# A change to a kernel

A Trainium2 kernel in Tile. Each change is traced through the code before it is run; then its result is given, and at the end why.

## The inputs

From the reference program:

~~~python
D_MODEL = 1024
BATCH = 1
SEQ = 256
DEPTH = 2
DEC_BATCH = 8
DEC_SEQ = 1
PAST_LEN = 1024
PAGE_SIZE = 128
HEAD_DIM = 64
ATT_WIDTH = D_MODEL // 2
N_HEADS = ATT_WIDTH // HEAD_DIM
N_KV = 2
HG = N_HEADS // N_KV
CMP_BLOCK = 32
CMP_STRIDE = 16
CMP_HID = 128
SLC_BLOCK = 64
N_SEL = 16
WINDOW = 512
Q_BLOCK = 128
FORCE_BONUS = 1e6
SSM_INNER = D_MODEL - ATT_WIDTH
SSM_HEAD_DIM = 64
SSM_HEADS = SSM_INNER // SSM_HEAD_DIM
SSM_GROUPS = 2
D_STATE = 64
SSM_CONV = 4
SSM_CHUNK = 128
CONV_DIM = SSM_INNER + 2 * SSM_GROUPS * D_STATE
D_FF = 2816
FFN_CONV = 3
IN_DIM = ATT_WIDTH + 6 * N_KV * HEAD_DIM + 3 * N_HEADS + SSM_INNER + CONV_DIM + SSM_HEADS
EPS = 1e-6
NEG = -1e30
BIG_POS = 2 ** 30
SCALE = HEAD_DIM ** -0.5
kernel_name = 'nsa_mamba2_hymba_convffn_decode_step'
_first_inputs = setup_inputs
_narrow_inputs = setup_inputs
~~~

The reference program's inputs, by name, type and shape:

~~~text
x_prompt: float32 [1, 256, 1024]
x_sample: float32 [8, 1, 1024]
cache_cmp_k: float32 [2, 80, 128, 2, 64]
cache_cmp_v: float32 [2, 80, 128, 2, 64]
cache_slc_k: float32 [2, 80, 128, 2, 64]
cache_slc_v: float32 [2, 80, 128, 2, 64]
state_win_k: float32 [2, 8, 512, 2, 64]
state_win_v: float32 [2, 8, 512, 2, 64]
state_ssm: float32 [2, 8, 8, 64, 64]
state_ssm_conv: float32 [2, 8, 3, 768]
state_ffn_conv: float32 [2, 8, 2, 2816]
page_table: int32 [8, 8]
c_prompt: float32 [1, 1024]
c_sample: float32 [8, 1024]
ada_w: float32 [2, 1024, 6144]
ada_b: float32 [2, 6144]
norm1_g: float32 [2, 1024]
norm2_g: float32 [2, 1024]
w_in: float32 [2, 1024, 2592]
cmpk_w1: float32 [2, 32, 64, 128]
cmpk_b1: float32 [2, 128]
cmpk_w2: float32 [2, 128, 64]
cmpv_w1: float32 [2, 32, 64, 128]
cmpv_b1: float32 [2, 128]
cmpv_w2: float32 [2, 128, 64]
ssm_conv_w: float32 [2, 4, 768]
ssm_conv_b: float32 [2, 768]
dt_bias: float32 [2, 8]
a_log: float32 [2, 8]
d_skip: float32 [2, 8]
ssm_norm_g: float32 [2, 512]
w_out: float32 [2, 1024, 1024]
ffn_w_up: float32 [2, 1024, 5632]
ffn_conv_w: float32 [2, 3, 2816]
ffn_conv_b: float32 [2, 2816]
ffn_w_down: float32 [2, 2816, 1024]
final_g: float32 [1024]
~~~

## The kernel

This version passes the check below. Parts that the changes do not touch are left out, as marked.

~~~python
from contextlib import ExitStack
import numpy as np
import concourse.bass as bass
import concourse.tile as tile
from concourse import mybir
from concourse._compat import with_exitstack
F32 = mybir.dt.float32
F32R = mybir.dt.float32r
I32 = mybir.dt.int32
AF = mybir.ActivationFunctionType
OP = mybir.AluOpType
AX = mybir.AxisListType
ET = mybir.EngineType
NL = 2
D = 1024
TP = 256
NS = 8
T = TP + NS
KC = 8
NFF = 22
PAST = 1024
NPG = 8
NPOOL = 80
NCMP = 63
EPS = 1e-6
TINY = 1.1754943508222875e-38
GELU_C = 0.7978845608028654
CONST_W = {}
from itertools import chain
ADA_BUFS = {"cmp": 3, "att": 2, "ffn": 4}
def _const_array():
    parts = []
    def add(name, a):
        a = np.asarray(a, np.float32)
        b = np.zeros((128, a.shape[1]), np.float32)
        b[:a.shape[0]] = a
        CONST_W[name] = (sum(x.shape[1] for x in parts), b.shape[1])
        parts.append(b)
    i = np.arange(128)
    slopes = 2.0 ** -(np.arange(8) + 1.0)
# ... lines 41 to 46 left out
    slope = np.where(live, slopes[h], 0.0)
    add("ident", np.eye(128))
    add("one", np.ones((128, 1)))
    tri = (i[:, None] <= i[None, :])
    add("tri", tri)
# ... lines 52 to 83 left out
    add("sum4", np.tile(np.eye(32), (4, 1)))
    add("iota", np.broadcast_to(np.arange(16.0), (128, 16)))
    return np.concatenate(parts, 1)
CONSTS = _const_array()
@with_exitstack
def decode_step(ctx, tc, I, O):
# ... lines 90 to 92 left out
        def __init__(self, name, engine):
            self.name, self.engine = name, engine
        def __getattr__(self, op):
            f = getattr(self.engine, op)
            def emit(*a, **k):
                ins = f(*a, **k)
                if self.name in pinned:
                    tc.keep_in_program_order(ins)
                return ins
            return emit
    V, S, G, PE = [Pinned(*z) for z in (("DVE", nc.vector), ("ACT", nc.scalar), ("POOL", nc.gpsimd), ("PE", nc.tensor))]
    P = ctx.enter_context(tc.tile_pool(name="sb", bufs=1))
    PS = ctx.enter_context(tc.tile_pool(name="ps", bufs=1, space=bass.MemoryType.PSUM))
# ... lines 106 to 108 left out
    def begin(name):
        c = tc.tile_pool(name=name, bufs=1, reuse_waits="tile")
        pools.append(c.__enter__())
        pools_names.append(name)
        return c
    def end(c):
        pools.pop()
        pools_names.pop()
        c.__exit__(None, None, None)
    def sb(shape, tag, bufs=1, dt=F32, pool=None):
        uid[0] += 1
        return (pool or P).tile([128] + list(shape), dt, tag=tag, bufs=bufs, name=f"{tag}_{uid[0]}")
    def ps(tag, bufs):
        uid[0] += 1
        return PS.tile([128, 512], F32, tag=tag, bufs=bufs, name=f"ps{tag}_{uid[0]}")
    def at():
        return ps("at", BANKS[0])
    def mm():
        return ps("mm", BANKS[1])
    def sx():
        return ps("at", BANKS[0])
    def fl():
        return ps("fl", 1)
    def s1(n=288):
        return sb([n], "s1", 6)
    def ph(shape, tag, bufs=1, dt=F32):
        return sb(shape, tag, bufs, dt, pools[-1])
    def small(shape, bufs=1, tag=None):
        return sb(shape, tag, bufs, F32, pools[-1])
# ... lines 138 to 140 left out
    K = {n: cst[:, o:o + w] for n, (o, w) in CONST_W.items()}
    ident, ones = K["ident"], K["one"].to_broadcast([128, 128])
    pt = P.tile([1, NS * NPG], I32, name="pt", tag="pt")
    load(pt, I["pt"])
    cT = s1()[:, :256].rearrange("p (a b) -> p a b", a=KC)
    load(cT, I["cT"])
    x = sb([KC, T], "x")
    th = s1()[:, :256].rearrange("p (a b) -> p a b", a=KC)
    S.activation(th, cT, AF.Tanh, scale=0.5)
    V.scalar_tensor_tensor(th, th, 1.0, cT, op0=OP.add, op1=OP.mult)
    cs = sb([KC, 32], "cs")
    V.tensor_scalar(cs, th, 0.5, None, op0=OP.mult)
    qz = sb([NS, 32], "qz")
    G.memset(qz, 0.0)
    def split(src, hi, lo):
        S.activation(hi, src, AF.Copy)
        V.tensor_tensor(lo, src, hi.bitcast(F32), op=OP.subtract)
    def wsplit(src):
        hi = sb([KC, 128], "whi", WB[0], F32R)
        lo = sb([KC, 128], "wlo", WB[1], F32R)
        split(src, hi, lo)
        return hi, lo
    def gemm8(out, w, a, a0=0, first=True, last=True, n=KC):
        whi, wlo = w
        ahi, alo = a
        for k in range(n):
            PE.matmul(out, whi[:, k, :], ahi[:, a0 + k, :], start=first and k == 0, stop=False)
            PE.matmul(out, whi[:, k, :], alo[:, a0 + k, :], start=False, stop=False)
            PE.matmul(out, wlo[:, k, :], ahi[:, a0 + k, :], start=False, stop=last and k == n - 1)
    def together(calls):
        for n, (out, w, a, start, stop) in enumerate(calls):
            if n == 0:
                PE.matmul(out, w, a, start=start, stop=stop)
                continue
            with tc.high_priority():
                tc.keep_in_program_order(PE.matmul(out, w, a, start=start, stop=stop))
    def rsqrt(m, y, t, ti):
        V.tensor_scalar(ti.bitcast(I32), m.bitcast(I32), 1, None, op0=OP.logical_shift_right)
        V.tensor_scalar(y.bitcast(I32), ti.bitcast(I32), -1.0, float(0x5F3759DF), op0=OP.mult, op1=OP.add)
        for _ in range(3):
            V.tensor_tensor(t, y, y, op=OP.mult)
            V.scalar_tensor_tensor(t, t, -0.5, m, op0=OP.mult, op1=OP.mult)
            V.scalar_tensor_tensor(y, t, 1.5, y, op0=OP.add, op1=OP.mult)
    rows = sb([384], "row")
    G.memset(rows, 1.0)
    def inv_roots(acc, n, scale):
        V.tensor_copy(rows[:n, :T], acc)
        o = at()
        for c in range(3):
            PE.matmul(o[:, n * c:n * c + n], rows[:n, 128 * c:128 * c + 128], ident[:n, :n], start=True, stop=True)
        m, y, t, ti = [sb([6], f"rs{i}")[:, :3 * n] for i in range(4)]
        V.tensor_scalar(m, o[:, :3 * n], scale, EPS, op0=OP.mult, op1=OP.add)
        rsqrt(m, y, t, ti)
        out = []
        for i in range(n):
            o = mm()[:, :T]
            for c in range(3):
                w = min(128, T - 128 * c)
                PE.matmul(o[:, 128 * c:128 * c + w], y[:w, n * c + i:n * c + i + 1].to_broadcast([w, 128]), ident[:w, :w],
                          start=True, stop=True)
            out.append(o)
        return out
    SUMS = []
    def square(k):
        sq = s1()[:, :T]
        S.activation(sq, x[:, k, :], AF.Square)
        if k == 0:
            SUMS.append(rows[:, :T])
            G.tensor_copy(SUMS[-1], sq)
        elif k < KC - 1:
            G.tensor_tensor(SUMS[-1], SUMS[-1], sq, op=OP.add)
        else:
            acc = at()[:1, :T]
            PE.matmul(acc, K["one"], SUMS[-1], start=True, stop=False)
            PE.matmul(acc, K["one"], sq, start=False, stop=True)
            SUMS[-1] = acc
    def norm(a, sh, hi, lo):
        rs, = inv_roots(SUMS[-1], 1, 1.0 / D)
        ts = sb([KC, NS], "ts", 1)
        V.tensor_tensor(ts, x[:, :, TP:], a[:, :, 1:9], op=OP.mult)
        V.tensor_tensor(ts, ts, rs[:, TP:].unsqueeze(1).to_broadcast([128, KC, NS]), op=OP.mult)
        V.tensor_tensor(ts, ts, sh[:, :, 1:9], op=OP.add)
        S.activation(hi[:, :, TP:], ts, AF.Copy)
        V.tensor_tensor(lo[:, :, TP:], ts, hi[:, :, TP:].bitcast(F32), op=OP.subtract)
        for k in range(KC):
            t = s1()[:, :TP]
            V.scalar_tensor_tensor(t, x[:, k, :TP], a[:, k, 0:1], rs[:, :TP], op0=OP.mult, op1=OP.mult)
            S.activation(hi[:, k, :TP], t, AF.Identity, bias=sh[:, k, 0:1])
            V.scalar_tensor_tensor(lo[:, k, :TP], t, sh[:, k, 0:1], hi[:, k, :TP].bitcast(F32), op0=OP.add,
                                   op1=OP.subtract)
    def residual(m, out, gate):
        V.scalar_tensor_tensor(x[:, m, :TP], out[:, :TP], gate[:, m, 0:1], x[:, m, :TP], op0=OP.mult, op1=OP.add)
        t = sb([NS], "rt", 2)
        V.tensor_tensor(t, out[:, TP:T], gate[:, m, 1:9], op=OP.mult)
        V.tensor_tensor(x[:, m, TP:], x[:, m, TP:], t, op=OP.add)
    def wtile(src):
        t = sb([KC, 128], "st", WB[2])
        load(t, src)
        return t
    def load_pages(dst, src, s, a0, n, p0=0, pn=NPG):
        _, ids = nc.values_load_multi_w_load_instructions(
            pt[0:1, s * NPG + p0:s * NPG + p0 + pn], engines=[ET.SP], min_val=0, max_val=NPOOL - 1,
            skip_runtime_bounds_check_because="page ids of the pool")
        for i, v in enumerate(ids):
            load(dst[:, i], src[bass.ds(v, 1), :, a0:a0 + n, :].rearrange("o p a f -> (o p) a f"))
    MOD = {}
    def run(gen):
        for _ in gen:
            pass
    def ada(l, js, wide=0):
        if l not in MOD:
            MOD[l] = sb([48, 9], "mod", 2)
            b = sb([48], "adab", 2)
            load(b, I["adab"][l])
            MOD[l, "b"] = b
        for j in js:
            acc = fl()[:, :256]
            for kk in range(0, KC, 2):
                two = []
                if wide:
                    t = ph([2, 4, 256], "cpg", wide)
                    two = [(kk, t[:, 0]), (kk + 1, t[:, 1])]
                for k in (kk, kk + 1):
                    name = pools_names[-1]
                    if not wide:
                        t = sb([4, 256], "ada", ADA_BUFS[name[:3]], F32, pools[-2] if name == "attn1" else pools[-1])
                        two.append((k, t))
                    load(two[k - kk][1], I["ada"][l, j, k])
                together([(acc[32 * g:32 * g + 32, :], cs[:, k, :], t[:, g, :], k == 1, k == KC - 2)
                          for k, t in reversed(two) for g in range(4)])
                yield
            m = sb([256], "adam", 1)
            S.activation(m, acc, AF.Copy)
            tr = fl()
            for i in range(2):
                PE.transpose(tr[:, i * 128:(i + 1) * 128], m[:, i * 128:(i + 1) * 128], ident)
            V.tensor_tensor(MOD[l][:, 8 * j:8 * j + 8, :].rearrange("p (g i) m -> p g i m", g=4),
                            tr[:, :256].rearrange("p (i g m) -> p g i m", i=2, g=4)[:, :, :, 0:9],
                            MOD[l, "b"][:, 8 * j:8 * j + 8].rearrange("p (g i) -> p g i", g=4)
                            .unsqueeze(3).to_broadcast([128, 4, 2, 9]), op=OP.add)
    def gain(l, j, ng):
        a = sb([KC, 9], "gain", 2)
        V.scalar_tensor_tensor(a, MOD[l][:, 8 * j:8 * j + 8, :], 1.0, ng.unsqueeze(2).to_broadcast([128, KC, 9]),
                               op0=OP.add, op1=OP.mult)
        return a
    PAR = {}
    def params(l):
# ... lines 288 to 292 left out
        for name, shape in PAR_SHAPES:
            n = int(np.prod(shape))
            v = t[:, o:o + n]
            o += n
            p[name] = v if len(shape) == 1 else v.rearrange(
                {2: "p (a b) -> p a b", 3: "p (a b c) -> p a b c"}[len(shape)],
                **dict(zip("ab", shape[:-1])))
# ... lines 300 to 308 left out
    def gelu2(u, n):
        for a in range(0, n, 252):
            b = min(n, a + 252)
            t = s1()[:, :b - a]
            S.activation(t, u[:, a:b], AF.Square)
            V.tensor_scalar(t, t, 0.044715, 1.0, op0=OP.mult, op1=OP.add)
            V.tensor_tensor(t, t, u[:, a:b], op=OP.mult)
            S.activation(t, t, AF.Tanh, scale=GELU_C)
            V.scalar_tensor_tensor(u[:, a:b], t, 1.0, u[:, a:b], op0=OP.add, op1=OP.mult)
    CMP = {}
    def compress(l, both, bufs):
# ... lines 320 to 323 left out
        W = {}
        def weights(kv):
            whi = ph([16, 128], f"cwh{kv * both}", 1, F32R)
            wlo = ph([16, 128], f"cwl{kv * both}", 1, F32R)
            for ab in range(2):
                split(wtile(I["cw1"][l, kv, :, 8 * ab:8 * ab + 8, :]), whi[:, 8 * ab:8 * ab + 8, :],
                      wlo[:, 8 * ab:8 * ab + 8, :])
            W[kv] = (whi, wlo)
        def pages(s, kv, n):
            t = ph([NPG, 2 if both else 1, 128], "cpg", bufs)
            load_pages(t[:, :, :n], I["cmpc"][l], s, kv, n)
            return t
        def unit(kv, sp, raws):
# ... lines 337 to 340 left out
            for jh in range(2):
# ... lines 342 to 348 left out
                for j in range(4):
                    for ab in range(2):
                        jj = ab * 8 + jh * 4 + j
                        a0 = 2 * ab
                        for w, d in ((whi, chi), (whi, clo), (wlo, chi)):
                            PE.matmul(o, w[:, jj, :], d[:, j, :, a0:a0 + 126], start=first,
                                      stop=(jh == 1 and j == 3 and ab == 1 and w is wlo))
                            first = False
            hid = ph([2, 126], "hid", 2)
            S.activation(hid, o, AF.Identity, bias=p["cb1"][:, kv:kv + 1])
# ... lines 359 to 374 left out
        late = None
        order = [(kv, sp) for sp in range(4) for kv in range(2)] if both else [(kv, sp) for kv in range(2) for sp in range(4)]
        for kv, sp in order:
            if kv not in W:
                weights(kv)
            if not both:
                raws = [pages(s, kv, 1)[:, :, 0, :] for s in (2 * sp, 2 * sp + 1)]
            elif kv == 0:
                pair = [pages(s, 0, 2) for s in (2 * sp, 2 * sp + 1)]
            if both:
# ... lines 385 to 391 left out
    def mtile(src, h, out=None):
        out = mm() if out is None else out
        gemm8(out[:, :T], wsplit(wtile(src)), h)
        return out
    def layer(l, A, pa, early, done, side, fill):
        p = PAR[l]
        def pha(shape, tag, bufs=1, dt=F32):
            return sb(shape, tag, bufs, dt, A)
# ... lines 400 to 404 left out
        for _ in range(GAP[l]):
            next(side, None)
        pb = begin(f"attn{l}") if early is None else None
        def slot(tag, shape, dt=F32):
            return sb(shape, tag, dict(whi=WB[0], wlo=WB[1], st=WB[2])[tag], dt)
        order = (0, 2, 4, 6, 1, 3, 5, 7)
        ring = []
        def fetch():
# ... lines 413 to 417 left out
            if i == 2:
                load(t, I["wst"][l, s])
                store(O["wst"][l, s], t)
                v = t.rearrange("p (a c f) -> p a c f", a=2, c=4)
                ring.append((v[:, 0], v[:, 1]))
            else:
                v = t.rearrange("p (c a f) -> p c a f", a=2, c=4)
                load_pages(v, I["slcc"][l], s, 0, 2, 4 * i, 4)
                ring.append((v[:, :, 0, :], v[:, :, 1, :]))
        first = iter(()) if early is None else early()
        w = sb([KC, 32], "st", WB[2])
        load(w, I["wgd"][l])
        o = mm()
        for k4 in range(0, KC, 4):
            for n in range(2):
                for c in range(4):
                    PE.matmul(o[32 * c:32 * c + 32, :T], w[:, k4 + c, :], h[n][:, k4 + c, :].bitcast(F32),
                              start=k4 == 0 and n == 0, stop=k4 > 0 and n == 1)
        S.activation(rows[:, :T], o[:, :T], AF.Copy)
        gdp = at()
        gdv = gdp[:, :96].rearrange("p (t c) -> p t c", t=3)
        for t in range(3):
            PE.matmul(gdv[:, t, :], rows[:, t * 128:(t + 1) * 128], K["sum4"], start=True, stop=True)
        gates = pha([3, 24], "gates", 1)
        S.activation(gates, gdv[:, :, :24], AF.Exp, scale=-1.0)
        V.tensor_scalar(gates, gates, 1.0, None, op0=OP.add)
        V.reciprocal(gates, gates)
        dt = pha([3, 8], "dt", 1)
        V.tensor_tensor(dt, gdv[:, :, 24:32], p["dtb"].unsqueeze(1).to_broadcast([128, 3, 8]), op=OP.add)
        mx, sz, sy, sa = [pha([3, 8], f"sp{i}") for i in range(4)]
        V.tensor_scalar(mx, dt, 0.0, None, op0=OP.max)
        V.scalar_tensor_tensor(sz, mx, -2.0, dt, op0=OP.mult, op1=OP.add)
        S.activation(sz, sz, AF.Exp)
        V.tensor_scalar(sy, sz, 2.0, None, op0=OP.add)
        V.reciprocal(sy, sy)
        V.tensor_tensor(sz, sz, sy, op=OP.mult)
        V.tensor_tensor(sy, sz, sz, op=OP.mult)
# ... lines 455 to 457 left out
        V.scalar_tensor_tensor(sa, sa, 1.0, sz, op0=OP.add, op1=OP.mult)
        V.scalar_tensor_tensor(dt, sa, 2.0, mx, op0=OP.mult, op1=OP.add)
        ea = pha([8], "ea")
        S.activation(ea, p["alog"], AF.Exp)
        dta = pha([3, 8], "dta", 1)
        V.scalar_tensor_tensor(dta, dt, -1.0, ea.unsqueeze(1).to_broadcast([128, 3, 8]), op0=OP.mult, op1=OP.mult)
        cst_in = pha([6, 32], "cstin", 1)
        load(cst_in, I["convst"][l])
        cout = pha([6, 35], "cout", 1)
        xc = pha([6, 288], "xc", 1)
        for m in range(6):
# ... lines 469 to 481 left out
            for k in range(1, 4):
                V.scalar_tensor_tensor(a, r[:, k:k + 288], p["convh"][:, m, k:k + 1], a, op0=OP.mult, op1=OP.add)
            t = s1()
            S.activation(t, a, AF.Tanh)
            V.scalar_tensor_tensor(xc[:, m, :], t, 1.0, a, op0=OP.add, op1=OP.mult)
        store(O["conv"][l], cout)
        zz = pha([4, T], "zz", 1)
        def gating():
            for m in range(4):
                split(wtile(I["win"][l, 16 + m]), *spare)
                o = mm()
                gemm8(o[:, :T], spare, h, n=4, last=False)
                yield
                gemm8(o[:, :T], [z[:, 4:] for z in spare], h, 4, first=False, n=4)
                t = s1()[:, :T]
                S.activation(t, o[:, :T], AF.Tanh, scale=0.5)
                V.scalar_tensor_tensor(zz[:, m, :], t, 1.0, o[:, :T], op0=OP.add, op1=OP.mult)
                yield
            outs.append(sb([KC, T], "hhi", 1, F32R))
            outs.append(sb([KC, T], "hlo", 1, F32R))
        q = pha([4, T], "q", 1)
        kv = pha([6, T], "kv", 1)
        for m in list(range(4, 10)) + list(range(4)):
# ... lines 505 to 511 left out
            if m < 4:
                S.activation(q[:, m, :], o[:, :T], AF.Copy, scale=0.125)
            else:
                S.activation(kv[:, m - 4, :], o[:, :T], AF.Copy)
        store(O["kv"][l], kv)
        vt = pha([2, 2, 128], "vt", 1)
        vn = pha([2, 128], "vn", 1)
        for b, m in ((0, 3), (1, 5)):
            o = at()
            for t in range(2):
                PE.transpose(o[:, t * 128:(t + 1) * 128], kv[:, m, t * 128:(t + 1) * 128], ident)
            PE.transpose(o[:8, 256:384], kv[:, m, TP:], ident)
            S.activation(vt[:, b], o[:, :256].rearrange("p (t f) -> p t f", t=2), AF.Copy)
            S.activation(vn[:8, b], o[:8, 256:384], AF.Copy)
# ... lines 526 to 530 left out
        def samples():
# ... lines 532 to 574 left out
            V.tensor_copy(imp, imp_p[:, :16])
            V.tensor_reduce(st4[:, 4:5], imp[:, 1:15], axis=AX.X, op=OP.min)
            pen = small([16], 1, "pen")
            V.memset(pen, 0.0)
# ... lines 579 to 584 left out
            pct = sx()
            PE.transpose(pct[:NCMP, :128], pcg, ident)
            pcT = small([128], 1, "pg")
            S.activation(pcT[:NCMP], pct[:NCMP, :128], AF.Copy)
            yield
            def base(i, sc):
                G.iota(sc, pattern=[[1, 512]], base=(-1024, -512, -512)[i], channel_multiplier=0,
                       allow_small_or_imprecise_dtypes=True)
                if i == 2:
                    V.tensor_scalar(sc, sc, K["slope"], None, op0=OP.mult)
                    return
                v = sc.rearrange("p (b k) -> p b k", k=64)
                V.scalar_tensor_tensor(v, v, K["slope"], pen[:, 8 * i:8 * i + 8].unsqueeze(2).to_broadcast([128, 8, 64]),
                                       op0=OP.mult, op1=OP.add)
            def scores(i, sc):
                o = sx()
                for n, s in enumerate(order):
                    c = s // 2
                    PE.matmul(o[32 * c:32 * c + 32, :], qz[:, s, :], ring[NS * i + n][0], start=s % 2 == 0, stop=s % 2 == 1)
                V.tensor_tensor(sc, sc, o, op=OP.add)
            def transposed(sc, pT):
                o = mm()
                for j in range(4):
                    PE.transpose(o[:, j * 128:(j + 1) * 128], sc[:, j * 128:(j + 1) * 128], ident)
                S.activation(pT, o.rearrange("p (a b) -> p a b", a=4), AF.Copy)
            def values(i, pT, out, cmp=False):
                Ov = mm()[:, :256].rearrange("p (s f) -> p s f", s=2)
                for sp in range(2):
                    if cmp:
                        for c in range(4):
                            rows = slice(32 * c, 32 * c + 32)
                            PE.matmul(Ov[rows, sp, :], pcT[:NCMP, rows], vc[:NCMP, 2 * c + sp, :], start=sp == 0, stop=False,
                                      skip_group_check=True)
                    for ch in range(4):
                        for c in range(4):
                            rows = slice(32 * c, 32 * c + 32)
                            PE.matmul(Ov[rows, sp, :], pT[:, ch, rows], ring[NS * i + 4 * sp + c][1][:, ch, :],
                                      start=sp == 0 and ch == 0 and not cmp, stop=sp == 1 and ch == 3, skip_group_check=True)
                    for c in range(4):
                        fetch()
                if out is None:
                    out = small([128], 1, "ov" + "s-w"[i])
                    V.tensor_scalar(out, Ov[:, 0, :], K["rmask"][:, 0:1], None, op0=OP.mult)
                else:
                    V.scalar_tensor_tensor(out, Ov[:, 0, :], K["rmask"][:, 0:1], out, op0=OP.mult, op1=OP.add)
                V.scalar_tensor_tensor(out, Ov[:, 1, :], K["rmask"][:, 1:2], out, op0=OP.mult, op1=OP.add)
# ... lines 631 to 635 left out
            for i in range(2):
# ... lines 637 to 643 left out
                if i == 0:
# ... lines 645 to 647 left out
                    V.tensor_tensor(sm[:, 4:5], sm[:, 2:3], sm[:, 3:4], op=OP.add)
                else:
                    V.tensor_scalar(sm[:, 5:6], sm[:, 0:1], -1.0, sm[:, 1:2], op0=OP.mult, op1=OP.min)
                    V.tensor_tensor(sm[:, 6:7], sm[:, 5:6], sm[:, 1:2], op=OP.subtract)
                    S.activation(sc, sc, AF.Exp, bias=sm[:, 5:6], accum_out=sm[:, 7:8])
# ... lines 653 to 696 left out
            o = sx()
            PE.transpose(o[:, :128], ov, ident)
            os_ = small([128], 1, "os_")
            S.activation(os_, o[:, :128], AF.Copy)
# ... lines 701 to 708 left out
        def blocks():
            hp = ph([2, 15, 2], "hp", 1)
            for b in range(2):
                raw = [wtile(I["cw1"][l, b, :, 8 * ab:8 * ab + 8, :]) for ab in range(2)]
                o = at()
                for g in range(2):
                    dup = s1()[:, :128]
                    G.tensor_copy(dup.rearrange("p (a d) -> p a d", a=2),
                                  ident[:, g * 64:g * 64 + 64].unsqueeze(1).to_broadcast([128, 2, 64]))
                    PE.matmul(o[:, g * 256:(g + 1) * 256], dup, kv[:, b, :TP], start=True, stop=True)
                kd = s1()[:, :272].rearrange("p (j n g) -> p j n g", j=8, g=2)
                G.memset(kd[:, :, 16, :], 0.0)
                for j2 in range(2):
                    S.activation(kd[64 * j2:64 * j2 + 64, :, :16, :], o[64 * j2:64 * j2 + 64].rearrange(
                        "p (g n j e) -> p e j n g", g=2, n=16, e=2)[:, j2], AF.Copy)
                yield
                acc = at()
                for ab in range(2):
                    for j in range(8):
                        c = 32 * (j % 4)
                        PE.matmul(acc[c:c + 32, :128], kd[:, j, ab:ab + 16, :].rearrange("p n g -> p (n g)"), raw[ab][:, j, :], start=ab == 0 and j < 4,
                                  stop=ab == 1 and j >= 4)
                part = s1()[:, :128]
                S.activation(part, acc[:, :128], AF.Copy)
                PE.matmul(acc[:, 128:160], part, K["sum4"], start=True, stop=True)
                S.activation(hp[:, b].rearrange("p n g -> p (n g)"), acc[:, 128:158], AF.Identity, bias=p["cb1"][:, b:b + 1])
                yield
            gelu2(hp.rearrange("p b n g -> p (b n g)"), 60)
            kvp = at()
            for g in range(2):
                PE.matmul(kvp[64 * g:64 * g + 64, :15], p["w2h"][:, 0, :], hp[:, 0, :, g], start=True, stop=True)
# ... lines 740 to 747 left out
            pp = ph([8, 2, 15], "pp", 1)
            o = at()
            for j in range(4):
                for t in range(2):
# ... lines 752 to 759 left out
            V.tensor_reduce(pmx, pv, axis=AX.X, op=OP.max)
            V.tensor_tensor(pv, pv, pmx.unsqueeze(2).to_broadcast([128, 16, 15]), op=OP.subtract)
            S.activation(pv, pv, AF.Exp)
            V.tensor_tensor(pp, pp, K["pmask"].rearrange("p (t n) -> p t n", t=2).unsqueeze(1).to_broadcast([128, 8, 2, 15]),
                            op=OP.mult)
            V.tensor_reduce(pmx, pv, axis=AX.X, op=OP.add)
            V.tensor_scalar(pmx, pmx, 1e-30, None, op0=OP.max)
            V.reciprocal(pmx, pmx)
            V.tensor_tensor(pmx.rearrange("p (h t) -> p h t", t=2), pmx.rearrange("p (h t) -> p h t", t=2),
                            gates[:, 0:2, 0:8].rearrange("p t h -> p h t"), op=OP.mult)
            V.tensor_tensor(pv, pv, pmx.unsqueeze(2).to_broadcast([128, 16, 15]), op=OP.mult)
            branch["p"], branch["v"] = pp, vcp
        def prompt():
            def scores(j, b, km):
                sc = ph([2, 3, 128], "psc", PSC)
                sm = small([2, 8], 2, "psm")
                o = [at() for _ in range(2)]
                for a, n in ((0, 128), (128, 256)):
                    for g in range(2):
# ... lines 779 to 800 left out
            def transposed(sc):
                out = []
                for g in range(2):
                    o = mm()
                    for a in range(3):
                        PE.transpose(o[:, a * 128:(a + 1) * 128], sc[:, g, a, :], ident)
                    out.append(ph([3, 128], "pT2", 2))
                    S.activation(out[g], o[:, :384].rearrange("p (a b) -> p a b", a=3), AF.Copy)
                return out
            def values(pT, acc, b):
                for a in range(2):
                    for g in range(2):
                        gs = slice(64 * g, 64 * g + 64)
                        PE.matmul(acc[gs, 128 * a:256], vt[:, b, a, gs], pT[g][:, 2 * a:2 + a, :], start=b == 0 and a == 0,
                                  stop=False)
            waiting, pT3 = [], None
            for i in range(8 + LAG):
                if pT3 is not None:
                    for g in range(2):
                        gs = slice(64 * g, 64 * g + 64)
                        PE.matmul(acc[gs, :], branch["v"][:15, gs], pT3[:15, g, :], start=False, stop=True)
                    split(acc, outs[0][:, j, :TP], outs[1][:, j, :TP])
                    pT3 = None
                if i < 8:
                    waiting.append(scores(i // 2, i % 2, (2, 4)[i % 2]))
                yield
                if i < LAG:
# ... lines 828 to 838 left out
                if b == 1:
                    run(blk)
                    run(gates_z)
                    o = at()
                    for z in range(4):
                        PE.transpose(o[:15, z * 128:(z + 1) * 128], branch["p"][:, 4 * (z // 2) + j, z % 2, :], ident)
                    pT3 = ph([2, 256], "pT3", 1)
                    S.activation(pT3[:15], o[:15].rearrange("p (g t) -> p g t", g=2), AF.Copy)
                yield
            for g in range(2):
                gs = slice(64 * g, 64 * g + 64)
                PE.matmul(acc[gs, :], branch["v"][:15, gs], pT3[:15, g, :], start=False, stop=True)
            split(acc, outs[0][:, j, :TP], outs[1][:, j, :TP])
        y = ph([4, T], "y", 1)
        spare = [slot(n, [KC, 128], F32R) for n in ("whi", "wlo")]
        outs = []
        def mb():
            return ps("at", BANKS[0])
        def space_prompt():
            csp = mb()
# ... lines 859 to 874 left out
            for c in range(2):
                o = mb()
                for m in range(4):
                    PE.transpose(o[:, m * 128:(m + 1) * 128], xc[:, m, c * 128:(c + 1) * 128], ident)
                yield
                V.tensor_tensor(xdt[:, c], o.rearrange("p (h e) -> p h e", h=8), dt[:, c, :].unsqueeze(2).to_broadcast([128, 8, 64]),
                                op=OP.mult)
            o = mb()
            for c in range(2):
                PE.transpose(o[:, c * 128:(c + 1) * 128], xc[:, 4, c * 128:(c + 1) * 128], ident)
            S.activation(bt, o[:, :256].rearrange("p (c l) -> p c l", c=2), AF.Copy)
            ee = cbee[:, 1]
            we = small([2, 8], 1, "we")
            dec = small([4], 1, "dec")
            LM = []
            for c in range(2):
                lm = slot(("whi", "wlo")[c], [8, 128])
                LM.append(lm)
                for hh in range(2):
                    o = mb()
                    for i in range(4):
                        PE.matmul(o[:, i * 128:(i + 1) * 128], dta[:, c, 4 * hh + i:4 * hh + i + 1].to_broadcast([128, 128]),
                                  K["tri"], start=True, stop=True)
                    for i in range(4):
# ... lines 899 to 908 left out
                    V.tensor_tensor(lm[:, 4 * hh:4 * hh + 4, :], lm[:, 4 * hh:4 * hh + 4, :],
                                    cb[:, hh, c, :].unsqueeze(1).to_broadcast([128, 4, 128]), op=OP.mult)
            S.activation(we, we, AF.Exp)
            for c in range(2):
                V.tensor_tensor(xw[:, c], xdt[:, c], we[:, c, :].unsqueeze(2).to_broadcast([128, 8, 64]), op=OP.mult)
            yield
            stp = mb()
# ... lines 916 to 921 left out
            hf = ph([4, 64], "hf", 1)
            V.tensor_tensor(hf, hs, dec.unsqueeze(2).to_broadcast([128, 4, 64]), op=OP.mult)
            V.tensor_tensor(hf, hf, stp[:, 256:512].rearrange("p (h e) -> p h e", h=4), op=OP.add)
            store(O["ssmp"][l], hf.rearrange("p h e -> p (h e)"))
# ... lines 926 to 944 left out
        def space_samples():
# ... lines 946 to 949 left out
            for i in range(2):
                PE.transpose(o[:8, i * 8:(i + 1) * 8], dd[:8, 8 * i:8 * i + 8], ident[:8, :8])
            ddT = small([16], 1, "ddT")
            S.activation(ddT[:8], o[:8, :16], AF.Copy)
            o = mb()
            for m in range(4):
                sel = s1()[:8, :128]
                G.tensor_copy(sel.rearrange("p (a d) -> p a d", a=2),
                              ident[:8, 2 * m:2 * m + 2].unsqueeze(2).to_broadcast([8, 2, 64]))
                PE.matmul(o[:, m * 16:(m + 1) * 16], sel, ddT[:8, :16], start=True, stop=True)
            dtx = small([4, NS], 1, "dtx")
# ... lines 961 to 966 left out
            for i in range(2):
                PE.transpose(o[:8, i * 128:(i + 1) * 128], xc[:, 4 + i, 259::4], ident)
            bc = small([2, 128], 1, "bc")
            S.activation(bc[:8], o[:8, :256].rearrange("p (b n) -> p b n", b=2), AF.Copy)
            ys = small([4, NS], 1, "ys")
            bds = [ph([1024], "mam", 2) for _ in range(2)]
            for g in range(2):
                V.tensor_tensor(bds[g][:8].rearrange("p (b s n) -> p b s n", b=2, s=NS),
                                bc[:8, :, 64 * g:64 * g + 64].unsqueeze(2).to_broadcast([8, 2, NS, 64]),
                                ident[:8, :8].unsqueeze(1).unsqueeze(3).to_broadcast([8, 2, NS, 64]), op=OP.mult)
            for g in range(2):
                yield
                h0 = slot("st", [2, NS, 64])
                load(h0, I["ssm"][l, :, 2 * g:2 * g + 2])
                G.tensor_tensor(h0, h0, dec_s[:, 2 * g:2 * g + 2, :].unsqueeze(3).to_broadcast([128, 2, NS, 64]), op=OP.mult)
                u = slot("st", [2, NS, 64])
                for b in range(2):
                    o = mb()
                    PE.matmul(o, ones[:8, :], bds[g][:8, 512 * b:512 * b + 512], start=True, stop=True)
                    yield
                    ov_ = o.rearrange("p (s n) -> p s n", s=NS)
                    for i in range(2):
                        if b == 0:
                            V.tensor_tensor(u[:, i], dtx[:, 2 * g + i, :].unsqueeze(2).to_broadcast([128, NS, 64]), ov_,
                                            op=OP.mult)
                        else:
                            V.tensor_tensor(u[:, i], h0[:, i], ov_, op=OP.mult)
                    if b == 0:
# ... lines 995 to 998 left out
        def gate():
            run(gates_z)
            acc = at()[:2, :T]
            for g in range(2):
                for i in range(2):
# ... lines 1004 to 1007 left out
                    V.scalar_tensor_tensor(y[:, m, :], y[:, m, :], 0.5, zz[:, m, :], op0=OP.mult, op1=OP.mult)
                    sq = s1()[:, :T]
                    S.activation(sq, y[:, m, :], AF.Square)
                    PE.matmul(acc, K["two"][:, 2 * g:2 * g + 2], sq, start=m == 0, stop=m == 3)
            yield
            roots = inv_roots(acc, 2, 1.0 / 256)
            yield
            for g in range(2):
# ... lines 1016 to 1020 left out
            for m in range(KC):
# ... lines 1022 to 1026 left out
                split(w, hi, lo)
                o = mm()
                gemm8(o[:, :T], (hi, lo), outs, 4, n=4)
                residual(m, o, mod[:, 16:24, :])
# ... lines 1031 to 1043 left out
        for m in range(KC):
# ... lines 1045 to 1047 left out
            split(w, hi, lo)
            o = mm()
            gemm8(o[:, :T], (hi, lo), outs, 0, n=4)
            if m:
                square(m - 1)
            residual(m, o, mod[:, 16:24, :])
        square(KC - 1)
        hhi = sb([KC, T], "hhi", 1, F32R)
        hlo = sb([KC, T], "hlo", 1, F32R)
# ... lines 1057 to 1062 left out
        AH = [ph([KC, T], "act", 6, F32R) for _ in range(3)]
        AL = [ph([KC, T], "act", 6, F32R) for _ in range(3)]
        bg = [compress(l + 1, 0, 4), chain(ada(l, (5,)), ada(l + 1, (0, 1)))] if l + 1 < NL else [iter(()), ada(l, (5,))]
        for f in range(NFF):
            if f % 2 == 0:
                next(bg[0], None)
            if f % 2 == 0 or f < 4:
                next(bg[1], None)
            o = mtile(I["wup"][l, 2 * f], h)
            r = sb([282], "xr", 2)
            G.memset(r[:, 0:2], 0.0)
            G.tensor_copy(r[:, 258:282], fst[:, f, :])
            S.activation(r[:, 2:258], o[:, :TP], AF.Copy)
            S.activation(r[:, 260:282:3], o[:, TP:T], AF.Copy)
            G.tensor_copy(fout[:, f, :], r[:, 256:282])
            a = sb([280], "xa", 2)
            S.activation(a, r[:, 0:280], AF.Identity, scale=p["ffnh"][:, f, 0:1], bias=p["ffnh"][:, f, 3:4])
            for k in range(1, 3):
                V.scalar_tensor_tensor(a, r[:, k:k + 280], p["ffnh"][:, f, k:k + 1], a, op0=OP.mult, op1=OP.add)
            t = s1()[:, :280]
            S.activation(t, a, AF.Tanh)
            V.scalar_tensor_tensor(a, t, 1.0, a, op0=OP.add, op1=OP.mult)
            o = mtile(I["wup"][l, 2 * f + 1], h, at())
            u = s1()[:, :T]
            V.tensor_tensor(u[:, :TP], a[:, :TP], o[:, :TP], op=OP.mult)
            V.tensor_tensor(u[:, TP:], a[:, 258:280:3], o[:, TP:T], op=OP.mult)
            split(u, AH[f // 8][:, f % 8, :], AL[f // 8][:, f % 8, :])
        store(O["ffn"][l], fout)
        for b in bg:
            run(b)
        rest = ada(l + 1, (2, 3)) if l + 1 < NL else iter(())
        steps = DOWN
        o = None
        for b in range(NFF):
                if b % 2 == 0 and steps:
                    steps -= 1
                    next(rest, None)
                whi, wlo = wsplit(wtile(I["wdn"][l, b]))
                for i in range(8):
                    m, k = divmod(b * 8 + i, NFF)
                    if k == 0:
                        o = mm()
                    ah, al = AH[k // 8][:, k % 8, :], AL[k // 8][:, k % 8, :]
                    PE.matmul(o[:, :T], whi[:, i, :], ah, start=k == 0, stop=False)
                    PE.matmul(o[:, :T], whi[:, i, :], al, start=False, stop=False)
                    PE.matmul(o[:, :T], wlo[:, i, :], ah, start=False, stop=k == NFF - 1)
                    if k == NFF - 1:
                        residual(m, o, mod[:, 40:48, :])
                    if k == NFF // 2 and m:
                        square(m - 1)
        square(KC - 1)
        end(pf)
        return rest
    params(0)
    pa = begin("att0")
    A = pools[-1]
    p0 = begin("cmp0")
    units = compress(0, 1, 4)
    load(x, I["xT"])
    shift = ada(0, (0, 1), 4)
    for k in range(KC - 1):
        square(k)
    for _ in range(3):
        next(shift)
    load(cst, I["consts"])
    square(KC - 1)
    run(shift)
    for _ in range(FIRST):
        next(units)
    params(1)
    rest = layer(0, A, pa, lambda: units, lambda: end(p0), ada(0, (2, 3)), [ada(0, (4,))])
    pa = begin("att1")
    layer(1, pools[-1], pa, None, lambda: None, chain(rest, ada(1, (4,))), [])
    rs, = inv_roots(SUMS[-1], 1, 1.0 / D)
    fg = sb([KC], "fg", 1)
    load(fg, I["fg"])
    for k in range(KC):
        t = s1()[:, :T]
        V.scalar_tensor_tensor(t, x[:, k, :], fg[:, k:k + 1], rs, op0=OP.mult, op1=OP.mult)
        (nc.sync, nc.scalar)[k % 2].dma_start(O["y"][:, k, :], t)
PAR_SHAPES = [("ng1", (8,)), ("ng2", (8,)), ("convw", (6, 5)), ("ffnw", (NFF, 4)), ("dtb", (8,)), ("alog", (8,)),
              ("dsk", (4,)), ("sng", (4,)), ("cb1", (2,)), ("cw2", (2, 64))]
PAR_OFF = {}
_o = 0
for _n, _s in PAR_SHAPES:
    PAR_OFF[_n] = _o
    _o += int(np.prod(_s))
WB = (3, 3, 4)
PAGES, PSC = 8, 3
BANKS = (4, 2)
LAG = 2
WAITS = (0, 0, 0, 1, 1)
SEQ = ("ZBPPMASZPZMBMZZASPSZPPPPSPZAMMMBPSPPZMMAPMMBPPMMSAPBMSPMSASPMBZSMPSPMMSPSPMMPSPPPPPMPPPMPPPMSSSPMAMPAPPMMAPPMMSMP",) * 2
CYCLE = "PMZSPAMPSMPBMZ"
GAP = (0, 0)
DOWN = 4
PINS = ()
FIRST, EARLY = 1, 1
SX, SZ, SQ = 1, 1, 1
RATE = (1, 1, 2, 1)
OUTS = {"y": (128, KC, T), "kv": (NL, 128, 6, T), "wst": (NL, NS, 128, 1024),
        "ssmp": (NL, 128, 256), "ssms": (NL, 128, 4, NS, 64), "conv": (NL, 128, 6, 35), "ffn": (NL, 128, NFF, 26)}
def _layout(inp):
    f = {k: np.asarray(v) for k, v in inp.items()}
    A = {}
    ca = np.ascontiguousarray
    A["consts"] = CONSTS
    A["pt"] = f["page_table"].reshape(1, -1).astype(np.int32)
    tok = np.concatenate([f["x_prompt"][0], f["x_sample"][:, 0]], 0)
    A["xT"] = ca(tok.reshape(T, KC, 128).transpose(2, 1, 0))
    c = np.concatenate([f["c_prompt"], f["c_sample"], np.zeros((23, D), np.float32)], 0)
    A["cT"] = ca(c.reshape(32, KC, 128).transpose(2, 1, 0))
    A["ada"] = ca(f["ada_w"].reshape(NL, KC, 128, 6, 4, 256).transpose(0, 3, 1, 2, 4, 5))
    A["adab"] = ca(f["ada_b"].reshape(NL, 48, 128).transpose(0, 2, 1))
    def vec(a, n):
        return a.reshape(NL, n, 128).transpose(0, 2, 1)
    dsk = np.repeat(f["d_skip"], 64, axis=1)
    rep = lambda a: np.broadcast_to(a[:, None, :], (NL, 128, a.shape[1]))
    parts = {
        "ng1": vec(f["norm1_g"], 8), "ng2": vec(f["norm2_g"], 8),
        "convw": np.concatenate([f["ssm_conv_w"], f["ssm_conv_b"][:, None]], 1).reshape(NL, 5, 6, 128).transpose(0, 3, 2, 1),
        "ffnw": np.concatenate([f["ffn_conv_w"], f["ffn_conv_b"][:, None]], 1).reshape(NL, 4, NFF, 128).transpose(0, 3, 2, 1),
        "dtb": rep(f["dt_bias"]), "alog": rep(f["a_log"]),
        "dsk": vec(dsk, 4), "sng": vec(f["ssm_norm_g"], 4),
        "cb1": np.stack([f["cmpk_b1"], f["cmpv_b1"]], 2),
        "cw2": np.stack([f["cmpk_w2"], f["cmpv_w2"]], 2),
    }
    A["par"] = ca(np.concatenate([parts[n].reshape(NL, 128, -1) for n, _ in PAR_SHAPES], 2))
    w = f["w_in"]
# ... lines 1192 to 1198 left out
    def tiles(a):
        n, kk, m = a.shape
        return ca(a.reshape(n, kk // 128, 128, m // 128, 128).transpose(0, 3, 2, 1, 4))
# ... lines 1202 to 1211 left out
    def w1(a):
        return a.reshape(NL, 16, 2, 64, 128).transpose(0, 2, 3, 1, 4).reshape(NL, 128, 16, 128)
    A["cw1"] = ca(np.stack([w1(f["cmpk_w1"]), w1(f["cmpv_w1"])], 1))
    def cmp(a):
        b = a.reshape(NL, NPOOL, 8, 8, 2, 2, 64)
        return b.transpose(0, 1, 4, 6, 3, 2, 5).reshape(NL, NPOOL, 128, 128)
# ... lines 1218 to 1233 left out
def _outputs(r):
# ... lines 1235 to 1238 left out
    for i in range(4):
        out.append(ca(kv[:, i, :TP]).reshape(NL, 1, TP, 2, 64))
        out.append(ca(kv[:, i, TP:]).reshape(NL, NS, 1, 2, 64))
    w = r["wst"].reshape(NL, NS, 128, 2, 4, 128)
    wk = w[:, :, :, 0].transpose(0, 1, 3, 4, 2).reshape(NL, NS, 512, 128)
    wv = w[:, :, :, 1].transpose(0, 1, 3, 2, 4).reshape(NL, NS, 512, 128)
    for old, i in ((wk, 4), (wv, 5)):
        out.append(ca(kv[:, i, :TP]).reshape(NL, 1, TP, 2, 64))
        out.append(np.concatenate([old[:, :, 1:], kv[:, i, TP:][:, :, None]], 2).reshape(NL, NS, 512, 2, 64))
    hf = r["ssmp"].reshape(NL, 2, 64, 4, 64).transpose(0, 1, 3, 4, 2)
    out.append(ca(hf).reshape(NL, 1, 8, 64, 64))
    out.append(ca(r["ssms"].reshape(NL, 128, 4, NS, 64).transpose(0, 3, 2, 1, 4)).reshape(NL, NS, 8, 64, 64))
    cv = r["conv"].reshape(NL, 128, 6, 35).transpose(0, 3, 2, 1).reshape(NL, 35, 768)
    out.append(ca(cv[:, None, :3]))
    out.append(ca(cv[:, 3:].reshape(NL, NS, 4, 768)[:, :, 1:]))
    fo = r["ffn"].reshape(NL, 128, NFF, 26).transpose(0, 3, 2, 1).reshape(NL, 26, 2816)
    out.append(ca(fo[:, None, :2]))
    out.append(ca(fo[:, 2:].reshape(NL, NS, 3, 2816)[:, :, 1:]))
    return tuple(out)
def kernel(**inputs):
    import concourse.bacc as _bacc
    from concourse.bass_utils import run_bass_kernel_spmd as _run
    arrays = _layout(inputs)
    nc = _bacc.Bacc("TRN2", target_bir_lowering=False, num_devices=1)
    I, O, feed = {}, {}, {}
    for n, a in arrays.items():
        feed[f"in_{n}_dram"] = np.ascontiguousarray(a)
        I[n] = nc.dram_tensor(f"in_{n}_dram", a.shape, mybir.dt.from_np(a.dtype), kind="ExternalInput").ap()
    for n, shape in OUTS.items():
        O[n] = nc.dram_tensor(f"out_{n}_dram", shape, F32, kind="ExternalOutput").ap()
# ... lines 1269 to 1273 left out
~~~

## The check

Each version is built for the chip and then run in the instruction-level simulator with its race detector on. The run must end, and the outputs must be finite and agree with the reference within bounds. A version can fail by a data race, a semaphore race, a deadlock, NaN or inf, wrong values, a read of memory that it has not written, or a refusal by the build. The simulator fills memory that was never written with NaN and refuses most reads of bytes that still belong to an earlier tile. Tile gives a tile its slot at its first write; tiles of one tag take their slots in the order in which the code first writes them, while other ready work may be reordered; a deadlock over slots is found when the kernel is built. The race detector takes semaphore waits and drains, with what follows from them, as order. Queue order serves between TensorE's matmuls and transposes, except in the row-tile case below; on another engine it does not order a compute instruction's write after an earlier compute instruction's read, whatever the distance. It also counts as data races, when nothing orders them, two engines on one PSUM bank and 32-partition quadrant, reads included; two matmuls from different row tiles of one tiling mode into one bank and quadrant; and two Pool instructions in which different Q7 cores both read or both write the same 16 partitions, the cores being counted from each operand's start partition. A wait on an engine's compute instruction covers its earlier compute instructions. Most reads of SBUF or PSUM bytes last written under another tensor's name are refused, padding included.

## Change 1, to the kernel above

~~~diff
--- before.py
+++ after.py
@@ -205,17 +205,41 @@
         sq = s1()[:, :T]
         S.activation(sq, x[:, k, :], AF.Square)
         if k == 0:
-            SUMS.append(rows[:, :T])
-            G.tensor_copy(SUMS[-1], sq)
-        elif k < KC - 1:
-            G.tensor_tensor(SUMS[-1], SUMS[-1], sq, op=OP.add)
-        else:
-            acc = at()[:1, :T]
-            PE.matmul(acc, K["one"], SUMS[-1], start=True, stop=False)
-            PE.matmul(acc, K["one"], sq, start=False, stop=True)
-            SUMS[-1] = acc
+            G.tensor_copy(rows[:, :T], sq)
+        elif k < KC - 2:
+            G.tensor_tensor(rows[:, :T], rows[:, :T], sq, op=OP.add)
+        if k < KC - 2:
+            return
+        if k == KC - 2:
+            SUMS.append(at())
+            for c in range(3):
+                PE.matmul(SUMS[-1][:, c:c + 1], rows[:, 128 * c:128 * c + 128], K["one"], start=c == 0, stop=False,
+                          skip_group_check=True)
+        for c in range(3):
+            w = min(128, T - 128 * c)
+            PE.matmul(SUMS[-1][:w, c:c + 1], sq[:, 128 * c:128 * c + w], K["one"], start=False, stop=k == KC - 1,
+                      skip_group_check=True)
+    def root():
+        m, y, t, u = [sb([6], f"rs{i}")[:, :3] for i in range(4)]
+        V.tensor_scalar(m, SUMS[-1][:, :3], 1.0 / D, EPS, op0=OP.mult, op1=OP.add)
+        V.tensor_scalar(y.bitcast(I32), m.bitcast(I32), -0.5, float(0x5F3759DF), op0=OP.mult, op1=OP.add)
+        V.tensor_tensor(t, y, y, op=OP.mult)
+        V.scalar_tensor_tensor(t, t, -0.5, m, op0=OP.mult, op1=OP.mult)
+        V.scalar_tensor_tensor(y, t, 1.5, y, op0=OP.add, op1=OP.mult)
+        V.tensor_tensor(t, y, y, op=OP.mult)
+        V.tensor_tensor(t, t, m, op=OP.mult)
+        V.scalar_tensor_tensor(u, t, -10.0 / 3.0, t, op0=OP.add, op1=OP.mult)
+        V.scalar_tensor_tensor(y, u, 5.0, y, op0=OP.add, op1=OP.mult)
+        d = s1()
+        V.scalar_tensor_tensor(d[:, :256].rearrange("p (c t) -> p c t", c=2),
+                               y[:, 0:2].unsqueeze(2).to_broadcast([128, 2, 128]), 0.375,
+                               ident.unsqueeze(1).to_broadcast([128, 2, 128]), op0=OP.mult, op1=OP.mult)
+        V.tensor_scalar(d[:, 256:T], ident[:, :NS], y[:, 2:3], 0.375, op0=OP.mult, op1=OP.mult)
+        o = mm()[:, :T]
+        PE.matmul(o, ones, d[:, :T], start=True, stop=True)
+        return o
     def norm(a, sh, hi, lo):
-        rs, = inv_roots(SUMS[-1], 1, 1.0 / D)
+        rs = root()
         ts = sb([KC, NS], "ts", 1)
         V.tensor_tensor(ts, x[:, :, TP:], a[:, :, 1:9], op=OP.mult)
         V.tensor_tensor(ts, ts, rs[:, TP:].unsqueeze(1).to_broadcast([128, KC, NS]), op=OP.mult)
@@ -1120,11 +1144,12 @@
     units = compress(0, 1, 4)
     load(x, I["xT"])
     shift = ada(0, (0, 1), 4)
-    for k in range(KC - 1):
+    for k in range(KC - 2):
         square(k)
     for _ in range(3):
         next(shift)
     load(cst, I["consts"])
+    square(KC - 2)
     square(KC - 1)
     run(shift)
     for _ in range(FIRST):
@@ -1133,7 +1158,7 @@
     rest = layer(0, A, pa, lambda: units, lambda: end(p0), ada(0, (2, 3)), [ada(0, (4,))])
     pa = begin("att1")
     layer(1, pools[-1], pa, None, lambda: None, chain(rest, ada(1, (4,))), [])
-    rs, = inv_roots(SUMS[-1], 1, 1.0 / D)
+    rs = root()
     fg = sb([KC], "fg", 1)
     load(fg, I["fg"])
     for k in range(KC):
~~~

### Trace

1. Hunks in order.
   - `square`: `rows[:, :T]` now gathers k = 0..5. At k = 6 an `at` bank is appended to `SUMS` and takes three start/no-start matmuls from `rows`. At k = 6 and k = 7 three more come from `sq`, into columns 0..2.
   - `root`, new: tags `rs0`..`rs3`, one `s1` tile `d`, one `mm` bank.
   - `norm`: `rs = root()` replaces `inv_roots`.
   - Start-up: `square(KC - 2)` moves behind `load(cst, I["consts"])`.
   - Final norm: `rs = root()`.

2. Loop over k with KC = 8, T = 264. At k = 0, `G.tensor_copy(rows[:, :T], sq)`. For k = 1..5 (`k < KC - 2`) the add runs, then the return. At k = 6 neither branch runs; the rows matmuls bring squares 0..5, and `sq` brings square 6. At k = 7 only `sq` is added. All eight chunks are counted once.

3. Shapes of the rows matmuls. `rows[:, 128 * c:128 * c + 128]` is a [128,128] stationary operand, and `K["one"]` is [128,1] moving, so the output is [128,1] with the token on the partition. For c = 2 columns 256..383 are read: 256..263 hold squares, 264..383 hold the 1.0 of `G.memset(rows, 1.0)`. The printed writers of `rows` touch `[:, :T]` or `[:n, :T]` only. Column 2 therefore holds 128.0 on partitions 8..127, finite and written.

4. Shapes of the `sq` matmuls. `w` = 128, 128, 8. For c = 2 the stationary operand is `sq[:, 256:264]`, the output `[:8, 2:3]`. No read goes past column 263 of the `s1` tile, so the unwritten columns 264..287 stay untouched.

5. Does `start=c == 0` harm columns 1 and 2? The Trainium skill's PSUM page says a first matmul clears the bits of the whole 2 KiB bank in the quadrants written, and that a matmul without the flag overwrites where the bit is clear. The c = 0 matmul writes 128 partitions, so all four quadrants are cleared. Columns 1 and 2 are then overwritten and their bits set; every `sq` matmul finds set bits and adds. The M = 8 write touches quadrant 0 only, where bits are already set.

6. That result depends on c = 0 being issued before c = 1 and c = 2. Could the scheduler swap them, since the columns are disjoint? The three share inputs `rows` and `K["one"]`, so they become ready together and have falling priority in code order. Tile also keeps dependencies by PSUM bank, with queue order between TensorE instructions. The `sq` matmuls each overlap a column already written. The order holds.

7. Row tiles in that bank: every one of these matmuls contracts over 128 partitions, so no two of them come from different row tiles. M = 8 changes the column side only. TensorE queue order therefore serves.

8. Constants at start-up. `K["one"]` is a slice of `cst`. Before the load only `range(KC - 2)`, k = 0..5, runs, and those calls return before touching `K`. `square(KC - 2)` and `square(KC - 1)` stand after `load(cst, I["consts"])`. Closed by that moved line.

9. Is the `at` bank, now taken at k = 6 rather than k = 7, starved or a cause of a slot cycle? `BANKS[0]` is 4.
   - Start-up: nothing stands between the two square calls.
   - Attention tail: at m = 7, `square(6)`, then `residual(7, ...)`, then `square(KC - 1)`; no `at()` between.
   - Down loop: m = 7, k = 11 is index 165, b = 20, i = 5. What follows is `wsplit` tiles and the current `mm` bank; `steps` ended at b = 6, so no `rest` is pulled.
   After square 7 the bank is held until the norm, as long as the old `acc` was. No further `at` tile is put ahead of its release by the printed lines. Lines 1057 to 1062 and 400 to 404 are left out and are not changed.

10. Interleaving at b = 20: the square matmuls fall inside an open `mm` group. They are in a different bank, and `first_mm` clears only the bank it writes, so the `o` group keeps its bits.

11. `SUMS` indexing: the append comes at k = 6 and readers use `SUMS[-1]` after k = 7. In k = 7 `SUMS[-1]` is the same bank. No reader of the removed `SUMS[-1] = rows` form is printed.

12. Reuse of `rows`. The gates code's `S.activation(rows[:, :T], ...)` comes after the k = 6 matmuls that read it, and `inv_roots` in `gate` writes `rows[:n, :T]` before the next k = 0 copy covers all 128 partitions. Tile sees these accesses on one tile and makes the cross-engine waits.

13. `root`, the seed. `y = int(m) * -0.5 + 0x5F3759DF`, converted back to I32. VectorE computes in FP32, so an integer near 1e9 is rounded by about 64, a relative error near 1e-5, small beside the 3.4% of the seed itself. The removed shift is replaced by the factor 0.5. Arithmetic on an I32 view also stood in `rsqrt`, so the form is known to build.

14. The refinement. One Newton step: t = y·y, then t·(-0.5)·m, then (t + 1.5)·y; the error falls to about 1.5·0.0344², near 1.8e-3. Then t = y²m and u = (t − 10/3)·t, y·(u + 5). Times 0.375 this is y·(15/8 − 10/8 t + 3/8 t²), the third-order form; at t = 1 it gives (1 − 10/3 + 5)·0.375 = 1. The remaining error is about 2.5·(1.8e-3)³, near 1.5e-8. Does the 0.375 reach every use? Both writes of `d` carry it, and `y` is used nowhere else.

15. Building `d`. d[p, 128c + t] = 0.375·y[p, c]·I[p, t] for c = 0, 1, and `d[:, 256:T]` uses `ident[:, :NS]` with `y[:, 2:3]`. Columns 0..263 are all written, and `d[:, :T]` is what the matmul reads. `ones` sums over partitions, so o[i, 128c + t] = 0.375·y[t, c]: the right token on every partition. In column block 256..263 only partitions 0..7 count; the others give finite times zero.

16. Legality. `m` reads one PSUM operand; the remaining VectorE operands are in SBUF and start at partition 0. A pointer scalar with an immediate is used in `tensor_scalar`; the skill's scalar rules only ask equal dtypes of two pointer scalars. N = 264 fits a bank. The `rs` tags have width 6, 3 used; `s1` and `mm` each get one tile, released after one use, so rings of 6 and 2 suffice.

17. Consumers: `norm` and the final loop read `rs[:, :TP]`, `rs[:, TP:]` and `rs`; `rs` is [128, 264], the old width.

18. Weighing: no place followed reached a failure. The riskiest new access is the addition into columns 1 and 2 without their own start; `start=c == 0` on the first rows matmul, followed by overwrites into cleared bits, closes it. The remaining doubt lies in unprinted lines and in scheduling of the `at` bank. The forecast is that the version passes.

Verdict before the run: it passes the check (chance of passing: 87 in 100).

### Result

The version passed the check.

## Why change 1 passed

A near version read memory that it had not written, or went out of bounds:

~~~text
RuntimeError: Attempt to read data for sbuf tensor cst_1_61 (id: 6) accessed memory that's uninitialized
~~~

From that version to this one:

~~~diff
--- before.py
+++ after.py
@@ -1145,9 +1145,10 @@
     load(x, I["xT"])
     shift = ada(0, (0, 1), 4)
-    for k in range(KC - 1):
+    for k in range(KC - 2):
         square(k)
     for _ in range(3):
         next(shift)
     load(cst, I["consts"])
+    square(KC - 2)
     square(KC - 1)
     run(shift)
~~~

The tightest place is the start-up order. In the changed `square`, chunk `KC - 2` = 6 is the first to read a constant: `PE.matmul(SUMS[-1][:, c:c + 1], rows[:, 128 * c:128 * c + 128], K["one"], ...)`. `K["one"]` is a slice of `cst`, and `cst` is filled only by `load(cst, I["consts"])`.

Chunks 0 to 5 leave at `if k < KC - 2: return` and touch only `x`, `sq` and `rows`. With `for k in range(KC - 2)` before the load, and `square(KC - 2)` after it, every read of `K["one"]` follows the write in code order, so Tile makes it wait.

The near version kept `range(KC - 1)`. `square(6)` was then traced before the load, with no earlier writer to wait for. Its message names the buffer `cst_1_61` as read while uninitialized; it does not name the instruction, but this matmul is very likely the reader, since only those lines differ. In the kernel before the change the same loop bound was safe, because `K["one"]` was read only at k = 7, behind the load.

The rule, that a tile must be written earlier in code order than it is read, comes from the code and that message.

On a chip. No chip run of this version is shown, and a pass in the simulator leaves that open.

The trace in hindsight. Step 8 decided it: it tied `K["one"]` to `cst` and named the moved call.

One statement in step 16 is false: `s1` and `mm` "each get one tile, released after one use". The `mm` bank returned by `root` is read once for `ts` and once in each of the eight trips of `norm`, nine reads, and eight times in the final loop. No further `mm()` is called inside either, so the conclusion stands.

Step 6's "falling priority in code order" is a guess about the scheduler. Step 9 passes over left-out lines. The pass settles, for the simulator's run, the doubts about `at` slots, the accumulation into columns 1 and 2, and the accuracy of the new root.

To carry over. When an accumulation is changed so that an earlier loop trip first reads a constant tile, check each call traced before that tile's load, with the loop bound worked out in numbers.
